# A change to a kernel

A Trainium2 kernel in raw Bass. Each change is traced through the code before it is run; then its result is given, and at the end why.

## The inputs

From the reference program:

~~~python
D_MODEL = 1024
BATCH = 1
SEQ = 512
DEPTH = 2
CHUNK = 64
HEAD_DIM = 64
A_HEADS = 8
A_LEFT_CHUNKS = 8
A_BAND = (A_LEFT_CHUNKS + 1) * CHUNK
REL_CLIP = 128
A_WIDTH = A_HEADS * HEAD_DIM
B_HEADS = 8
B_KV_HEADS = 2
B_WINDOW = 128
B_LEFT_CHUNKS = B_WINDOW // CHUNK - 1
B_BAND = (B_LEFT_CHUNKS + 1) * CHUNK
B_WIDTH = B_HEADS * HEAD_DIM
B_KV_WIDTH = B_KV_HEADS * HEAD_DIM
N_BRANCHES = 2
IN_COLS = 3 * A_WIDTH + B_WIDTH + 2 * B_KV_WIDTH + N_BRANCHES * D_MODEL
D_FF = 2816
N_EXPERTS = 8
TOP_K = 2
D_FF_EXPERT = 1408
N_DENSE = (DEPTH + 1) // 2
N_MOE = DEPTH // 2
EPS = 1e-6
NEG_INF = -1e30
kernel_name = "hybrid_chunk_relpos_swa_sink_moe"
_drawn_inputs = setup_inputs
def setup_inputs(seed: int = 0) -> dict:
    key = jax.random.key(seed)
    ks = jax.random.split(key, 20)
    def nrm(k, shape, scale):
        return jax.random.normal(k, shape, jnp.float32) * scale
    return {
        "x": nrm(ks[0], (BATCH, SEQ, D_MODEL), 1.0),
        "norm_mix": 1.0 + nrm(ks[1], (DEPTH, D_MODEL), 0.05),
        "w_in": nrm(ks[2], (DEPTH, D_MODEL, IN_COLS), D_MODEL ** -0.5),
        "b_gate": nrm(ks[3], (DEPTH, N_BRANCHES * D_MODEL), 0.1),
        "rel_bias": nrm(ks[4], (DEPTH, A_HEADS, 2 * REL_CLIP + 1), 0.1),
        "sinks": nrm(ks[5], (DEPTH, B_HEADS), 0.5),
        "w_branch_a": nrm(ks[6], (DEPTH, A_WIDTH, D_MODEL), A_WIDTH ** -0.5),
        "w_branch_b": nrm(ks[7], (DEPTH, B_WIDTH, D_MODEL), B_WIDTH ** -0.5),
        "w_out": nrm(ks[8], (DEPTH, D_MODEL, D_MODEL), D_MODEL ** -0.5),
        "norm_ffn": 1.0 + nrm(ks[9], (DEPTH, D_MODEL), 0.05),
        "ffn_w_gate": nrm(ks[10], (N_DENSE, D_MODEL, D_FF), D_MODEL ** -0.5),
        "ffn_w_up": nrm(ks[11], (N_DENSE, D_MODEL, D_FF), D_MODEL ** -0.5),
        "ffn_w_down": nrm(ks[12], (N_DENSE, D_FF, D_MODEL), D_FF ** -0.5),
        "w_router": nrm(ks[13], (N_MOE, D_MODEL, N_EXPERTS), D_MODEL ** -0.5),
        "moe_w_gate": nrm(ks[14], (N_MOE, N_EXPERTS, D_MODEL, D_FF_EXPERT), D_MODEL ** -0.5),
        "moe_w_up": nrm(ks[15], (N_MOE, N_EXPERTS, D_MODEL, D_FF_EXPERT), D_MODEL ** -0.5),
        "moe_w_down": nrm(ks[16], (N_MOE, N_EXPERTS, D_FF_EXPERT, D_MODEL), D_FF_EXPERT ** -0.5),
        "norm_final": 1.0 + nrm(ks[17], (D_MODEL,), 0.05),
    }
def setup_inputs(seed=0):
    import zlib
    import numpy as np
    out = dict(_drawn_inputs(seed))
    spreads = {}
    factors = {'b_gate': 3.989, 'rel_bias': 2.921, 'sinks': 3.804}
    for name, (base, spread) in spreads.items():
        noise = np.random.default_rng([zlib.crc32(name.encode()), seed]).standard_normal(out[name].shape)
        drawn = base * np.exp(spread * noise) if base else spread * noise
        out[name] = __import__('jax').numpy.asarray(drawn.astype(out[name].dtype))
    for name, factor in factors.items():
        out[name] = (out[name] * factor).astype(out[name].dtype)
    return out
~~~

## The kernel

This version passes the check below. Parts that the changes do not touch are left out, as marked.

~~~python
from contextlib import ExitStack
import concourse.bass as bass
from concourse import mybir
F32 = mybir.dt.float32
F32R = mybir.dt.float32r
BF16 = mybir.dt.bfloat16
U32 = mybir.dt.uint32
I32 = mybir.dt.int32
ALU = mybir.AluOpType
ACT = mybir.ActivationFunctionType
AX = mybir.AxisListType
P = 128
D = 1024
T = 512
DEPTH = 2
KD = D // P
TT = T // P
HEADS = 8
HD = 64
D_FF = 2816
KF = D_FF // P
REL = 128
EPS = 1e-6
SCALE = HD ** -0.5
MASKED = -1e30
UNIT = 8 * P
RAW = 4
SPL = 2
N_PROJ, N_V, N_GATE, N_BR, N_OUT = 13, 5, 16, 8, 8
# ... lines 30 to 34 left out
N_GU = 2 * KF
DOWN_TILES = (8, 8, 6)
N_DOWN = 3 * KD
N_FFN = N_GU + N_DOWN
# ... lines 39 to 44 stand in the diff
KFE = D_FFE // P
CHUNKS = (4, 4, 3)
M_RAW, M_SPL = 7, 5
M_UNITS = 8 * len(CHUNKS) + KFE
# ... lines 49 to 53 left out
def build_kernel(nc, xT, g_mix, w_in, b_gate, rel_ext, sinks, w_a, w_b, w_out, g_ffn, w_gu, w_down, w_router,
                 moe_gu, moe_down, g_ffn_row, g_final_row, out):
    ctx = ExitStack()
    with ctx:
        def sb(name, shape, dt=F32, where=ctx):
            return where.enter_context(nc.sbuf_tensor(name, shape, dt))
        def sem(name):
            return ctx.enter_context(nc.semaphore(name))
# ... lines 62 to 68 stand in the diff
        h_hi = sb("h_hi", [P, KD, T], F32R, dense)
        h_lo = sb("h_lo", [P, KD, T], F32R, dense)
        raw = sb("raw", [P, RAW, UNIT], F32, dense)
        w_hi = sb("w_hi", [P, SPL, UNIT], F32R, dense)
        w_lo = sb("w_lo", [P, SPL, UNIT], F32R, dense)
        attn = ExitStack()
        gates = sb("gates", [P, N_GATE, T], F32, attn)
        kq_hi = sb("kq_hi", [P, N_PROJ, T], F32R, attn)
        kq_lo = sb("kq_lo", [P, N_PROJ, T], F32R, attn)
# ... lines 78 to 96 stand in the diff
        ffn = ExitStack()
        a_hi = sb("a_hi", [P, KF, T], F32R, ffn)
        a_lo = sb("a_lo", [P, KF, T], F32R, ffn)
        silu = sb("silu", [P, 2, T], F32, ffn)
# ... lines 101 to 106 left out
        x_rows = sb("x_rows", [P, TT, D], F32, routed)
        h_rows = sb("h_rows", [P, 2, D], F32, routed)
        g_row = sb("g_row", [P, D], F32, routed)
        rt = sb("rt", [P, 12, TT, EXPERTS], F32, routed)
        r1 = sb("r1", [P, 12, TT], F32, routed)
        picks = sb("picks", [P, TT, EXPERTS], BF16, routed)
        before = sb("before", [P, P], BF16, routed)
# ... lines 114 to 133 left out
        gf_row = h_rows[:, 0, :]
        h_dram = nc.dram_tensor("h_dram", [T + 1, D], F32, kind="Internal").ap()
        y_dram = nc.dram_tensor("y_dram", [2 * T, D], F32, kind="Internal").ap()
# ... lines 137 to 158 stand in the diff
        y_hi_ready, y_lo_ready = sem("y_hi_ready"), sem("y_lo_ready")
        gated, merged32, merged_hi, merged_lo = sem("gated"), sem("merged32"), sem("merged_hi"), sem("merged_lo")
        silu_ready, act_ready, a_hi_ready, a_lo_ready = sem("silu_ready"), sem("act_ready"), sem("a_hi_ready"), sem("a_lo_ready")
# ... lines 162 to 168 stand in the diff
        route_consts, route_step, picks_ready, ranks_ready = sem("route_consts"), sem("route_step"), sem("picks_ready"), sem("ranks_ready")
        pads_sent, places_ready, entries_sent, lists_in, counts_ready = sem("pads_sent"), sem("places_ready"), sem("entries_sent"), sem("lists_in"), sem("counts_ready")
# ... lines 171 to 183 left out
        N_SMALL = 7
# ... lines 185 to 191 left out
        UNITS = list(expert_units())
# ... lines 193 to 195 left out
        Y_BANKS = (6, 2)
# ... lines 197 to 200 left out
        def step(s):
            hh, qb = s // TT, s % TT
            if hh < HEADS:
                return dict(hh=hh, qb=qb, a=True, q=4 + hh // 2, k=hh // 2, rows=HD * (hh % 2), v=hh // 2,
                            k0=0, nk=(qb + 1) * P)
            j, g = (hh - HEADS) // 2, hh % 2
# ... lines 207 to 212 stand in the diff
        NORMS = 2 * DEPTH
        block = ctx.enter_context(nc.Block())
# ... lines 215 to 221 stand in the diff
            for layer in range(DEPTH):
                sp.dma_start(sink[:, layer, :], bass.AP(tensor=sinks.tensor, offset=layer * HEADS, ap=[[0, P], [1, HEADS]])).then_inc(small_in, 16)
                sp.dma_start(far[:, layer, :], bass.AP(tensor=rel_ext.tensor, offset=layer * HEADS * 384,
# ... lines 225 to 273 left out
            for t in range(TT):
                sp.wait_ge(out_ready, t + 1)
                sp.dma_start(out[t * P:(t + 1) * P, :], x_rows[:, t, :]).then_inc(out_sent, 16)
# ... lines 277 to 287 stand in the diff
                               pattern=[[1, P]], channel_multiplier=1).then_inc(consts, 1)
            pool.iota(alibi[:], [[-1, 2 * P]], base=2 * P - 1, channel_multiplier=-1,
                      allow_small_or_imprecise_dtypes=True).then_inc(const_step, 1)
            pool.wait_ge(const_step, 3)
            pool.memset(alibi[0:HD, 0:2 * HD], -MASKED).then_inc(const_step, 1)
            pool.wait_ge(const_step, 4)
            pool.memset(alibi[HD:P, 0:HD], -MASKED).then_inc(const_step, 1)
            pool.wait_ge(const_step, 5)
            pool.memset(alibi[HD:P, 3 * HD:4 * HD], -MASKED).then_inc(const_step, 1)
# ... lines 297 to 304 stand in the diff
            steps = [0]
# ... lines 306 to 380 left out
        def _(act_):
# ... lines 382 to 431 stand in the diff
                    n = n0 + U_V + u
                    if u < N_V:
                        A.wait_ge(unit_done, n + 1)
# ... lines 435 to 439 left out
                    if u >= 1:
                        i = layer * N_V + u - 1
                        A.wait_ge(vT_turned, i + 1)
                        A.activation(v_hi[:, :, (u - 1) * P:u * P],
# ... lines 444 to 456 stand in the diff
                        A.wait_ge(nmax_ready, s + 1)
                        c = s % 4
                        if not st["a"]:
                            A.activation(stat[:, 3, c:c + 1], sink[:, layer, st["head"]:st["head"] + 1], ACT.Exp,
                                         bias=stat[:, 1, c:c + 1]).then_inc(sink_exp, 1)
                        A.activation(probs[:, s % 2, 0:st["nk"]], ps[:, S_BANK + s % 2, 0:st["nk"]], ACT.Exp,
                                     bias=stat[:, 1, c:c + 1], accum_out=stat[:, 2, c:c + 1]).then_inc(exp_ready, 1)
                    if tick % TT == 1 and tick < STEPS - TT:
                        bias_split(layer * 2 * HEADS + tick // TT + 1)
                    if (tick - 4) in GATES_AT:
                        g = GATES_AT[tick - 4]
                        n = n0 + U_GATE + g
                        A.wait_ge(unit_done, n + 1)
# ... lines 470 to 481 stand in the diff
                    n = n0 + U_BR + 2 * i
                    A.wait_ge(unit_done, n + 1)
                    split_hi(n + 2)
                    A.wait_ge(unit_done, n + 2)
                    split_hi(n + 3)
                    for mm in range(2):
                        m = layer * KD + 2 * i + mm
# ... lines 489 to 494 stand in the diff
                    if layer == 0 or n + 2 <= last:
                        split_hi(n + 2)
                    square((norm_i + 1) * KD + u, u)
                root(norm_i + 1)
# ... lines 499 to 508 stand in the diff
                                A.wait_ge(act_ready, f - 1)
                            A.activation(silu[:, f % 2, :], ps[:, n % 2, :], ACT.Silu).then_inc(silu_ready, 1)
# ... lines 511 to 516 stand in the diff
                        if (u + 2) % 3 == 2 and u + 2 < N_DOWN:
                            split_hi(n + 2, DOWN_TILES[2] * P)
# ... lines 519 to 577 left out
            for t in range(TT):
# ... lines 579 to 581 left out
                A.activation(r1[:, 9, t:t + 1], r1[:, 8, t:t + 1], ACT.Sqrt, scale=1.0 / D, bias=eps[:, 0:1]).then_inc(root_ready, 1)
        @block.vector
# ... lines 584 to 591 stand in the diff
                V.wait_ge(squared, i + 1)
                if k == 0:
                    if i:
                        V.wait_ge(h32_ready, i)
                    V.tensor_copy(norm[:], ps[:, SQ_BANK + i % 2, :]).then_inc(summed, 1)
                else:
# ... lines 598 to 631 stand in the diff
                rms(norm_i, layer)
                for u in range(N_PROJ):
                    n = n0 + u
# ... lines 635 to 639 left out
                for u in range(N_V + 1):
                    if u < N_V:
                        split_lo(n0 + U_V + u + 2)
                    if u >= 1:
                        i = layer * N_V + u - 1
                        V.wait_ge(v_hi_ready, i + 1)
                        lo_of(v_lo[:, :, (u - 1) * P:u * P],
                              ps[:, T_BANK + i % 2, :].rearrange("p (t c) -> p t c", c=P),
                              v_hi[:, :, (u - 1) * P:u * P]).then_inc(v_lo_ready, 1)
                def bias_split(hh):
# ... lines 650 to 658 stand in the diff
                        V.wait_ge(scores_ready, s + 1)
                        if st["a"]:
                            V.tensor_reduce(stat[:, 1, c:c + 1], sc[:, 0:nk], AX.X, ALU.max, negate=True).then_inc(nmax_ready, 1)
# ... lines 662 to 666 left out
                    if 1 <= tick < STEPS + 1:
# ... lines 668 to 677 left out
                        V.tensor_scalar(t[:, 0:nk], t[:, 0:nk], stat[:, 5, c:c + 1], None, ALU.mult).then_inc(probs_ready, 1)
                    if 2 <= tick < STEPS + 2:
# ... lines 680 to 692 stand in the diff
                        V.wait_ge(y_hi_ready, H + 1)
                        lo_of(kq_lo[r:r + HD, st["q"], :], ps[r:r + HD, O_BANK + hh % 2, :],
                              kq_hi[r:r + HD, st["q"], :]).then_inc(y_lo_ready, 1)
# ... lines 696 to 752 left out
            def link(ins):
                steps[0] += 1
                ins.then_inc(route_step, 1)
# ... lines 756 to 763 stand in the diff
            link(V.tensor_copy(lg, ps[:, 2, :].rearrange("p (t c) -> p t c", c=P)[:, :, 0:EXPERTS]))
            def largest(values, chosen, top):
                link(V.tensor_reduce(top, values, AX.X, ALU.max))
# ... lines 767 to 795 left out
            for t in range(TT):
# ... lines 797 to 803 stand in the diff
                V.wait_ge(m_hi_ready, done + (u + 1))
                V.tensor_tensor(m_lo[:, u % M_SPL, 0:cols], m_raw[:, u % M_RAW, 0:cols],
                                m_hi[:, u % M_SPL, 0:cols].bitcast(F32), ALU.subtract).then_inc(m_lo_ready, 1)
# ... lines 807 to 842 left out
            for t in range(TT + 1):
# ... lines 844 to 850 left out
                if t >= 1:
# ... lines 852 to 854 left out
                    V.scalar_tensor_tensor(out=x_rows[:, t - 1, :], in0=x_rows[:, t - 1, :], scalar=r1[:, 6, t - 1:t],
                                           in1=gf_row, op0=ALU.mult, op1=ALU.mult).then_inc(out_ready, 1)
        @block.tensor
        def _(E):
# ... lines 859 to 876 stand in the diff
                if i >= 2:
                    E.wait_ge(v_lo_ready, i - 1)
# ... lines 879 to 900 stand in the diff
                    n = n0 + U_V + u
                    if u < N_V:
# ... lines 903 to 906 left out
                        x_unit(n, n % 2).then_inc(unit_done, 1)
                    if u >= 1:
# ... lines 909 to 915 stand in the diff
                        if tick % 4 == 0 and half == 0:
                            unit_ready(n)
# ... lines 918 to 933 left out
                    if tick < STEPS:
                        s, st = layer * STEPS + tick, step(tick)
                        r, k0, nk, qb = st["rows"], st["k0"], st["nk"], st["qb"]
                        H = layer * 2 * HEADS + st["hh"]
                        if s >= 2:
# ... lines 939 to 975 stand in the diff
                E.wait_ge(drained_act, (layer + 1) * N_GATE)
# ... lines 977 to 987 left out
                for u in range(N_OUT):
# ... lines 989 to 994 left out
                    for k in range(KD):
                        if u == 0 and k >= KD - 2:
                            E.wait_ge(merged_lo, layer * KD + k + 1)
                        mm = tile_products(n, k, T_BANK + n % 2, h_hi[:, k, :], h_lo[:, k, :], k == 0, k == KD - 1)
                    mm.then_inc(unit_done, 1)
# ... lines 1000 to 1017 stand in the diff
                    for u in range(N_DOWN):
                        n = FFN_START + N_GU + u
                        m, part = u // 3, u % 3
# ... lines 1021 to 1030 left out
            def turn_x(t):
                if t:
                    E.wait_ge(x_copied, t)
                for k in range(KD):
                    tr = E.transpose(ps[:, k // 4, (k % 4) * P:(k % 4 + 1) * P], xs[:, k, t * P:(t + 1) * P], ident[:])
# ... lines 1036 to 1045 stand in the diff
                mm = tile_products(U_ROUTER, k, 6, h_hi[:, k, :], h_lo[:, k, :], k == 0, k == KD - 1)
            mm.then_inc(unit_done, 1)
            E.wait_ge(logits_ready, 1)
            for t in range(TT):
                tr = E.transpose(ps[:, 2, t * P:(t + 1) * P], logits_T[:, t * P:(t + 1) * P], ident[:])
# ... lines 1051 to 1058 left out
            for b in range(TT):
                mm = E.matmul(ps[:, 3, 64:64 + EXPERTS], all_ones[:], picks[:, b, :], start=b == 0, stop=b == TT - 1)
# ... lines 1061 to 1067 stand in the diff
                    if sl and k % 4 == 0:
                        E.wait_ge(xt_lo_ready, done + (k // 4 + 1))
                    tr = E.transpose(ps[:, k // 4, (k % 4) * P:(k % 4 + 1) * P], xg[:, sl, k * P:(k + 1) * P], ident[:])
# ... lines 1071 to 1140 left out
    A, Bw = 512, 512
    w_in = np.asarray(i["w_in"])
    o = np.cumsum([0, 512, 512, 512, 512, 128, 128, 2048])
    cols = lambda a, n: np.arange(a, a + n)
# ... lines 1145 to 1165 left out
        xT=f(x.T.reshape(8, 128, 512).transpose(1, 0, 2)),
# ... lines 1167 to 1190 left out
~~~

## The check

Each version is built for the chip and then run in the instruction-level simulator with its race detector on. The run must end, and the outputs must be finite and agree with the reference within bounds. A version can fail by a data race, a semaphore race, a deadlock, NaN or inf, wrong values, a read of memory that it has not written, or a refusal by the build. The simulator fills memory that was never written with NaN and refuses most reads of bytes that still belong to an earlier tile.

## Change 1, to the kernel above

~~~diff
--- before.py
+++ after.py
@@ -39,6 +39,7 @@
 MIX_START = (0, N_MIX + N_FFN)
 FFN_START = N_MIX
 STEPS = 2 * HEADS * TT
+PT_BLOCKS = 10
 U_ROUTER = MIX_START[1] + N_MIX
 EXPERTS = 8
 D_FFE = 1408
@@ -62,7 +63,12 @@
         norm = sb("norm", [P, T])
         ident = sb("ident", [P, P])
         ones = sb("ones", [P, P])
+        mean_of = sb("mean_of", [P, 1])
+        warm = sb("warm", [P, 1])
+        idle = sb("idle", [P, P], BF16)
         eps = sb("eps", [P, 1])
+        root_ = sb("root_", [P, TT])
+        rinv = sb("rinv", [P, 2 * DEPTH, TT])
         gains = sb("gains", [P, 2 * DEPTH, KD])
         dense = ExitStack()
         xs = sb("xs", [P, KD, T], F32, dense)
@@ -78,19 +84,18 @@
         v_hi = sb("v_hi", [P, TT, N_V * P], F32R, attn)
         v_lo = sb("v_lo", [P, TT, N_V * P], F32R, attn)
         probs = sb("probs", [P, 2, T], F32, attn)
-        pT_hi = sb("pT_hi", [P, 2, T], F32R, attn)
-        pT_lo = sb("pT_lo", [P, 2, T], F32R, attn)
-        bias = sb("bias", [P, 2 * P], F32, attn)
+        pT_hi = sb("pT_hi", [P, PT_BLOCKS, P], F32R, attn)
+        pT_lo = sb("pT_lo", [P, PT_BLOCKS, P], F32R, attn)
+        bias = norm[:, 0:2 * P]
         bias_hi = sb("bias_hi", [P, 2, 2 * P], F32R, attn)
         bias_lo = sb("bias_lo", [P, 2, 2 * P], F32R, attn)
         flip = sb("flip", [P, P], F32, attn)
         flip_r = sb("flip_r", [P, P], F32R, attn)
-        far_hi = sb("far_hi", [P, DEPTH, HEADS], F32R, attn)
-        far_lo = sb("far_lo", [P, DEPTH, HEADS], F32R, attn)
         alibi = sb("alibi", [P, 2 * P], F32, attn)
         far = sb("far", [P, DEPTH, HEADS], F32, attn)
         sink = sb("sink", [P, DEPTH, HEADS], F32, attn)
         nsink = sb("nsink", [P, DEPTH, HEADS], F32, attn)
+        nfar = sb("nfar", [P, DEPTH, HEADS], F32, attn)
         bg = sb("bg", [P, DEPTH, N_GATE], F32, attn)
         stat = sb("stat", [P, 6, 4], F32, attn)
         attn.close()
@@ -137,22 +142,22 @@
         list_dram = nc.dram_tensor("list_dram", [P * LISTS, 2], U32, kind="Internal").ap()
         ps = ctx.enter_context(nc.psum_tensor("ps", [P, 8, T], F32))
         S_BANK, T_BANK, O_BANK, SUM_BANK = 2, 4, 6, 7
-        SQ_BANK, H32_BANK = 2, 4
+        SQ_BANK, H32_BANK, IDLE_BANK = 2, 4, 6
         raw_full = [sem(f"raw_full{i}") for i in range(RAW)]
         hi_ready, lo_ready = sem("hi_ready"), sem("lo_ready")
         unit_done = sem("unit_done")
         small_in = sem("small_in")
-        x_in = sem("x_in")
-        consts = sem("consts")
+        x_in = [sem(f"x_in{k}") for k in range(KD)]
+        basics, consts = sem("basics"), sem("consts")
         const_step = sem("const_step")
         drained_act, drained_dve = sem("drained_act"), sem("drained_dve")
         x_updated, squared, summed = sem("x_updated"), sem("squared"), sem("summed")
-        sum_bcast, rms_base, rms_ready = sem("sum_bcast"), sem("rms_base"), sem("rms_ready")
+        mean_ready, norm_root, rinv_ready, diag_ready, rinv_spread = (sem(n) for n in ("mean_ready", "norm_root", "rinv_ready", "diag_ready", "rinv_spread"))
         h32_ready, h_hi_ready, h_lo_ready = sem("h32_ready"), sem("h_hi_ready"), sem("h_lo_ready")
         kq_hi_ready = sem("kq_hi_ready")
         vT_copied, vT_turned, v_hi_ready, v_lo_ready = sem("vT_copied"), sem("vT_turned"), sem("v_hi_ready"), sem("v_lo_ready")
         bias_in, bias_masked, bias_hi_ready, bias_lo_ready = sem("bias_in"), sem("bias_masked"), sem("bias_hi_ready"), sem("bias_lo_ready")
-        far_hi_ready, flip_ready = sem("far_hi_ready"), sem("flip_ready")
+        flip_ready = sem("flip_ready")
         scores_ready, max_ready, nmax_ready = sem("scores_ready"), sem("max_ready"), sem("nmax_ready")
         sink_exp, exp_ready, denom, rcp_ready, probs_ready = sem("sink_exp"), sem("exp_ready"), sem("denom"), sem("rcp_ready"), sem("probs_ready")
         pT_ready, pT_hi_ready, pT_lo_ready, pv_done = sem("pT_ready"), sem("pT_hi_ready"), sem("pT_lo_ready"), sem("pv_done")
@@ -162,7 +167,6 @@
         out_sent = sem("out_sent")
         m_full = [sem(f"m_full{i}") for i in range(M_RAW)]
         m_hi_ready, m_lo_ready, m_done = sem("m_hi_ready"), sem("m_lo_ready"), sem("m_done")
-        rinv_turned, rinv_ready = sem("rinv_turned"), sem("rinv_ready")
         x_turned, x_copied = sem("x_turned"), sem("x_copied")
         logits_ready, logits_turned = sem("logits_ready"), sem("logits_turned")
         gap_ready, gap_exp = sem("gap_ready"), sem("gap_exp")
@@ -207,6 +211,28 @@
             k0 = max(qb - 1, 0) * P
             return dict(hh=hh, qb=qb, a=False, q=8 + j, k=12, rows=HD * g, v=4, head=j + 4 * g,
                         k0=k0, nk=(qb + 1) * P - k0)
+        def own_blocks(s):
+            st = step(s)
+            nb, q = st["nk"] // P, s % 2
+            if st["qb"] < 2:
+                return slice(q, q + 7 * (nb - 1) + 1, 7)
+            b = 2 + 2 * (st["k0"] // P - (0 if st["a"] else 1)) + q
+            return slice(b, b + 2 * (nb - 1) + 1, 2)
+        def pair_products(p):
+            if p % 2 == 0:
+                return [(0, 0, 0, 2), (1, 8, 1, 1)]
+            if step(2 * p)["a"]:
+                return [(0, 2, 2, 2), (1, 4, 2, 2), (2, 6, 2, 2), (3, 9, 3, 1)]
+            return [(2, 4, 2, 2), (1, 2, 2, 1), (3, 7, 3, 1)]
+        THIRD = (MIX_START[0] + 2, MIX_START[1] + 2, FFN_START + 2)
+        def split_of(n, c0, c1):
+            if n not in THIRD:
+                return w_hi[:, n % SPL, c0:c1], w_lo[:, n % SPL, c0:c1]
+            if n == FFN_START + 2:
+                parts = a_hi[:, KF - 2:KF, :], a_lo[:, KF - 2:KF, :]
+            else:
+                parts = gates[:, 0:2, :].bitcast(F32R), gates[:, 2:4, :].bitcast(F32R)
+            return tuple(a.rearrange("p g t -> p (g t)")[:, c0:c1] for a in parts)
         def branch_banks(i):
             return (2, 4) if i % 2 == 0 else (6, 0)
         GATES_AT = {4 * g: g for g in range(N_GATE)}
@@ -215,7 +241,7 @@
         @block.sync
         def _(sp):
             for k in range(KD):
-                sp.dma_start(xs[:, k, :], xT[:, k, :]).then_inc(x_in, 16)
+                sp.dma_start(xs[:, k, :], xT[:, k, :]).then_inc(x_in[k], 16)
             sp.dma_start(gains[:, 0:DEPTH, :], g_mix).then_inc(small_in, 16)
             sp.dma_start(gains[:, DEPTH:2 * DEPTH, :], g_ffn).then_inc(small_in, 16)
             sp.dma_start(bg[:], b_gate).then_inc(small_in, 16)
@@ -277,11 +303,14 @@
             sp.wait_ge(out_sent, 16 * TT)
         @block.gpsimd
         def _(pool):
+            pool.memset(idle[:], 0.0)
+            pool.memset(eps[:], EPS).then_inc(basics, 1)
             pool.memset(ident[:], 0.0).then_inc(const_step, 1)
-            pool.memset(ones[:], 1.0 / D).then_inc(consts, 1)
+            pool.memset(ones[:], 1.0)
+            pool.memset(mean_of[:], 1.0 / D).then_inc(basics, 1)
             pool.wait_ge(const_step, 1)
             pool.affine_select(out=ident[:], in_=ident[:], compare_op=ALU.not_equal, fill=1.0, base=0,
-                               pattern=[[-1, P]], channel_multiplier=1).then_inc(consts, 1)
+                               pattern=[[-1, P]], channel_multiplier=1).then_inc(basics, 1)
             pool.memset(flip[:], 0.0).then_inc(const_step, 1)
             pool.wait_ge(const_step, 2)
             pool.affine_select(out=flip[:], in_=flip[:], compare_op=ALU.not_equal, fill=1.0, base=1 - P,
@@ -297,8 +326,10 @@
             pool.wait_ge(const_step, 6)
             pool.sem_inc(consts, 1)
             for i in range(DEPTH * HEADS):
-                if i:
+                if i % HEADS:
                     pool.wait_ge(bias_lo_ready, i)
+                else:
+                    pool.wait_ge(h_lo_ready, (2 * (i // HEADS) + 1) * KD)
                 pool.dma_start(bias[:], bass.AP(tensor=rel_ext.tensor, offset=i * 384, ap=[[1, P], [1, 2 * P]])).then_inc(bias_in, 16)
                 pool.wait_ge(bias_in, 16 * (i + 1))
                 pool.memset(bias[HD:P, 3 * HD:4 * HD], MASKED).then_inc(bias_masked, 1)
@@ -382,50 +413,57 @@
             A = act_
             def split_hi(n, cols=UNIT):
                 A.wait_ge(raw_full[n % RAW], 16 * (n // RAW + 1))
-                if n >= SPL:
+                if n >= SPL and n not in THIRD:
                     A.wait_ge(unit_done, n - SPL + 1)
-                A.activation(w_hi[:, n % SPL, 0:cols], raw[:, n % RAW, 0:cols], ACT.Copy).then_inc(hi_ready, 1)
+                A.activation(split_of(n, 0, cols)[0], raw[:, n % RAW, 0:cols], ACT.Copy).then_inc(hi_ready, 1)
             def square(i, k):
                 if i < KD:
-                    A.wait_ge(x_in, 16 * KD)
+                    A.wait_ge(x_in[k], 16)
                 else:
                     A.wait_ge(x_updated, i - KD + 1)
                 if i >= 2:
                     A.wait_ge(summed, i - 1)
                 A.activation(ps[:, SQ_BANK + i % 2, :], xs[:, k, :], ACT.Square).then_inc(squared, 1)
+            def warm_root():
+                A.activation(warm[:], eps[:], ACT.Sqrt)
             def root(j):
-                A.wait_ge(sum_bcast, j + 1)
-                A.activation(norm[:], ps[:, SUM_BANK, :], ACT.Sqrt, bias=eps[:, 0:1]).then_inc(rms_base, 1)
+                A.wait_ge(mean_ready, j + 1)
+                A.activation(root_[:], ps[:, SUM_BANK, 0:TT], ACT.Sqrt, bias=eps[:, 0:1]).then_inc(norm_root, 1)
             def bias_split(H):
                 layer, hh = H // (2 * HEADS), H % (2 * HEADS)
                 if H >= 2:
                     A.wait_ge(scores_ready, TT * (H - 1))
                 if hh < HEADS:
                     A.wait_ge(bias_masked, layer * HEADS + hh + 1)
-                    A.activation(bias_hi[:, H % 2, :], bias[:], ACT.Copy).then_inc(bias_hi_ready, 1)
+                    A.activation(bias_hi[:, H % 2, :], bias, ACT.Identity, bias=nfar[:, layer, hh:hh + 1]).then_inc(bias_hi_ready, 1)
                 else:
                     A.activation(bias_hi[:, H % 2, :], alibi[:], ACT.Copy,
                                  scale=-2.0 ** -(step(TT * hh)["head"] + 1)).then_inc(bias_hi_ready, 1)
             def h_split(i):
                 A.wait_ge(h32_ready, i + 1)
                 A.activation(h_hi[:, i % KD, :], ps[:, H32_BANK + i % 2, :], ACT.Copy).then_inc(h_hi_ready, 1)
-            split_hi(0)
-            split_hi(1)
-            A.wait_ge(consts, 6)
-            A.activation(flip_r[:], flip[:], ACT.Copy).then_inc(flip_ready, 1)
-            A.activation(far_hi[:], far[:], ACT.Copy).then_inc(far_hi_ready, 1)
+            A.wait_ge(basics, 1)
+            warm_root()
             for k in range(KD):
                 square(k, k)
             for layer in range(DEPTH):
                 n0 = MIX_START[layer]
                 norm_i = 2 * layer
                 root(norm_i)
+                if layer == 0:
+                    split_hi(0)
+                    split_hi(1)
                 for k in range(KD):
                     h_split(norm_i * KD + k)
+                split_hi(n0 + 2)
+                if layer == 0:
+                    A.wait_ge(consts, 4)
+                    A.activation(flip_r[:], flip[:], ACT.Copy).then_inc(flip_ready, 1)
                 for u in range(N_PROJ):
                     n = n0 + u
                     A.wait_ge(unit_done, n + 1)
-                    split_hi(n + 2)
+                    if u:
+                        split_hi(n + 2)
                     A.activation(kq_hi[:, u, :], ps[:, n % 2, :], ACT.Copy,
                                  scale=SCALE if 4 <= u < 12 else 1.0).then_inc(kq_hi_ready, 1)
                 for u in range(N_V + 1):
@@ -444,13 +482,14 @@
                                      ps[:, T_BANK + i % 2, :].rearrange("p (t c) -> p t c", c=P),
                                      ACT.Copy).then_inc(v_hi_ready, 1)
                 bias_split(layer * 2 * HEADS)
-                for tick in range(STEPS + 4):
+                for tick in range(STEPS + 5):
                     if 2 <= tick < STEPS + 2:
                         s, st = layer * STEPS + tick - 2, step(tick - 2)
                         A.wait_ge(pT_ready, s + 1)
-                        if s >= 2:
-                            A.wait_ge(pv_done, s - 1)
-                        A.activation(pT_hi[:, s % 2, 0:st["nk"]], ps[:, T_BANK + s % 2, 0:st["nk"]],
+                        if s >= 4:
+                            A.wait_ge(pv_done, s // 2 - 1)
+                        A.activation(pT_hi[:, own_blocks(tick - 2), :],
+                                     ps[:, T_BANK + s % 2, 0:st["nk"]].rearrange("p (b c) -> p b c", c=P),
                                      ACT.Copy).then_inc(pT_hi_ready, 1)
                     if tick < STEPS:
                         s, st = layer * STEPS + tick, step(tick)
@@ -470,12 +509,12 @@
                         split_hi(n + 2)
                         A.activation(gates[:, g, :], ps[:, n % 2, :], ACT.Tanh, scale=0.5,
                                      bias=bg[:, layer, g:g + 1]).then_inc(drained_act, 1)
-                    if tick >= 7 and (tick - 7) % 4 == 0:
-                        hh = (tick - 7) // 4
+                    if tick >= 8 and tick % 4 == 0:
+                        hh = (tick - 8) // 4
                         H = layer * 2 * HEADS + hh
                         st = step(4 * hh)
                         r = st["rows"]
-                        A.wait_ge(pv_done, 4 * (H + 1))
+                        A.wait_ge(pv_done, 2 * (H + 1))
                         A.activation(kq_hi[r:r + HD, st["q"], :], ps[r:r + HD, O_BANK + hh % 2, :],
                                      ACT.Copy).then_inc(y_hi_ready, 1)
                 for i in range(N_BR // 2):
@@ -489,6 +528,7 @@
                         A.wait_ge(merged32, m + 1)
                         A.activation(h_hi[:, 2 * i + mm, :], probs[:, 0, :], ACT.Copy, scale=0.5).then_inc(merged_hi, 1)
                 last = n0 + N_MIX
+                warm_root()
                 for u in range(N_OUT):
                     n = n0 + U_OUT + u
                     A.wait_ge(unit_done, n + 1)
@@ -499,10 +539,12 @@
                 for k in range(KD):
                     h_split((norm_i + 1) * KD + k)
                 if layer == 0:
+                    split_hi(FFN_START + 2)
                     for u in range(N_GU):
                         n = FFN_START + u
                         A.wait_ge(unit_done, n + 1)
-                        split_hi(n + 2)
+                        if u:
+                            split_hi(n + 2)
                         f = u // 2
                         if u % 2 == 0:
                             if f >= 2:
@@ -511,6 +553,7 @@
                         else:
                             A.wait_ge(act_ready, f + 1)
                             A.activation(a_hi[:, f, :], act[:, f % 2, :], ACT.Copy).then_inc(a_hi_ready, 1)
+                    warm_root()
                     for u in range(N_DOWN):
                         n = FFN_START + N_GU + u
                         A.wait_ge(unit_done, n + 1)
@@ -584,8 +627,8 @@
         def _(V):
             def split_lo(n, cols=UNIT):
                 V.wait_ge(hi_ready, n + 1)
-                V.tensor_tensor(w_lo[:, n % SPL, 0:cols], raw[:, n % RAW, 0:cols],
-                                w_hi[:, n % SPL, 0:cols].bitcast(F32), ALU.subtract).then_inc(lo_ready, 1)
+                hi, lo = split_of(n, 0, cols)
+                V.tensor_tensor(lo, raw[:, n % RAW, 0:cols], hi.bitcast(F32), ALU.subtract).then_inc(lo_ready, 1)
             def lo_of(out, full, hi):
                 return V.tensor_tensor(out, full, hi.bitcast(F32), ALU.subtract)
             def sum_squares(i, k):
@@ -598,34 +641,38 @@
                     V.wait_ge(summed, i)
                     V.tensor_tensor(norm[:], norm[:], ps[:, SQ_BANK + i % 2, :], ALU.add).then_inc(summed, 1)
             def rms(j, gi):
-                V.wait_ge(rms_base, j + 1)
-                V.reciprocal(norm[:], norm[:]).then_inc(rms_ready, 1)
-                V.wait_ge(rms_ready, j + 1)
+                V.wait_ge(norm_root, j + 1)
+                V.reciprocal(rinv[:, j, :], root_[:]).then_inc(rinv_ready, 1)
+                V.wait_ge(rinv_ready, j + 1)
+                V.tensor_tensor(norm[:].rearrange("p (t c) -> p t c", c=P), ident[:].unsqueeze(1).to_broadcast([P, TT, P]),
+                                rinv[:, j, :].unsqueeze(2).to_broadcast([P, TT, P]), ALU.mult).then_inc(diag_ready, 1)
+                if j == 0:
+                    split_lo(0)
+                    split_lo(1)
+                V.wait_ge(rinv_spread, j + 1)
                 for k in range(KD + 1):
                     i = j * KD + k
                     if k < KD:
                         if k >= 2:
                             V.wait_ge(h_lo_ready, i - 1)
                         V.scalar_tensor_tensor(out=ps[:, H32_BANK + i % 2, :], in0=xs[:, k, :],
-                                               scalar=gains[:, gi, k:k + 1], in1=norm[:],
+                                               scalar=gains[:, gi, k:k + 1], in1=ps[:, SUM_BANK, :],
                                                op0=ALU.mult, op1=ALU.mult).then_inc(h32_ready, 1)
                     if k >= 1:
                         V.wait_ge(h_hi_ready, i)
                         lo_of(h_lo[:, k - 1, :], ps[:, H32_BANK + (i - 1) % 2, :], h_hi[:, k - 1, :]).then_inc(h_lo_ready, 1)
-            V.wait_ge(small_in, 16 * N_SMALL)
-            V.memset(eps[:], EPS)
-            V.tensor_scalar(bg[:], bg[:], 0.5, None, ALU.mult)
-            V.tensor_scalar(nsink[:], sink[:], -1.0, None, ALU.mult).then_inc(consts, 1)
-            V.wait_ge(consts, 5)
-            V.scalar_tensor_tensor(out=alibi[:], in0=alibi[:], scalar=-1.0, in1=alibi[:], op0=ALU.mult,
-                                   op1=ALU.max).then_inc(consts, 1)
-            V.wait_ge(consts, 6)
-            V.wait_ge(far_hi_ready, 1)
-            lo_of(far_lo[:], far[:], far_hi[:]).then_inc(far_hi_ready, 1)
-            split_lo(0)
-            split_lo(1)
+            def small_consts():
+                V.wait_ge(small_in, 16 * N_SMALL)
+                V.tensor_scalar(bg[:], bg[:], 0.5, None, ALU.mult)
+                V.tensor_scalar(nfar[:], far[:], -1.0, None, ALU.mult)
+                V.tensor_scalar(nsink[:], sink[:], -1.0, None, ALU.mult).then_inc(consts, 1)
+                V.wait_ge(consts, 3)
+                V.scalar_tensor_tensor(out=alibi[:], in0=alibi[:], scalar=-1.0, in1=alibi[:], op0=ALU.mult,
+                                       op1=ALU.max).then_inc(consts, 1)
+                V.wait_ge(consts, 4)
             for k in range(KD):
                 sum_squares(k, k)
+            small_consts()
             for layer in range(DEPTH):
                 n0 = MIX_START[layer]
                 norm_i = 2 * layer
@@ -650,9 +697,11 @@
                     if hh < HEADS:
                         H = layer * 2 * HEADS + hh
                         V.wait_ge(bias_hi_ready, H + 1)
-                        lo_of(bias_lo[:, H % 2, :], bias[:], bias_hi[:, H % 2, :]).then_inc(bias_lo_ready, 1)
+                        V.scalar_tensor_tensor(out=bias_lo[:, H % 2, :], in0=bias, scalar=nfar[:, layer, hh:hh + 1],
+                                               in1=bias_hi[:, H % 2, :].bitcast(F32), op0=ALU.add,
+                                               op1=ALU.subtract).then_inc(bias_lo_ready, 1)
                 bias_split(0)
-                for tick in range(STEPS + 4):
+                for tick in range(STEPS + 5):
                     if tick < STEPS:
                         s, st = layer * STEPS + tick, step(tick)
                         c, nk, sc = s % 4, st["nk"], ps[:, S_BANK + s % 2, :]
@@ -680,13 +729,15 @@
                         s, st = layer * STEPS + tick - 2, step(tick - 2)
                         nk = st["nk"]
                         V.wait_ge(pT_hi_ready, s + 1)
-                        lo_of(pT_lo[:, s % 2, 0:nk], ps[:, T_BANK + s % 2, 0:nk], pT_hi[:, s % 2, 0:nk]).then_inc(pT_lo_ready, 1)
+                        mine = own_blocks(tick - 2)
+                        lo_of(pT_lo[:, mine, :], ps[:, T_BANK + s % 2, 0:nk].rearrange("p (b c) -> p b c", c=P),
+                              pT_hi[:, mine, :]).then_inc(pT_lo_ready, 1)
                     if tick % TT == 1 and tick < STEPS - TT:
                         bias_split(tick // TT + 1)
                     if (tick - 4) in GATES_AT:
                         split_lo(n0 + U_GATE + GATES_AT[tick - 4] + 2)
-                    if tick >= 7 and (tick - 7) % 4 == 0:
-                        hh = (tick - 7) // 4
+                    if tick >= 8 and tick % 4 == 0:
+                        hh = (tick - 8) // 4
                         H = layer * 2 * HEADS + hh
                         st = step(4 * hh)
                         r = st["rows"]
@@ -756,8 +807,6 @@
                 V.wait_ge(route_step, steps[0])
             def each(a):
                 return a.unsqueeze(2).to_broadcast([P, TT, EXPERTS])
-            V.wait_ge(rinv_turned, 1)
-            link(V.tensor_copy(r1[:, 7, :], ps[:, 7, :].rearrange("p (t c) -> p t c", c=P)[:, :, 0]))
             V.wait_ge(route_consts, 1)
             rank8, twice_e, lg, hit, key, first_, rest, second, posn, step_, dest = (rt[:, j, :, :] for j in range(11))
             V.wait_ge(logits_turned, 1)
@@ -797,7 +846,7 @@
                 V.wait_ge(x_copied, t + 1)
                 if t >= 2:
                     V.wait_ge(h_row_sent[t % 2], 16 * (2 if t % 2 == 0 else 1))
-                V.scalar_tensor_tensor(out=h_rows[:, t % 2, :], in0=x_rows[:, t, :], scalar=r1[:, 7, t:t + 1], in1=g_row[:],
+                V.scalar_tensor_tensor(out=h_rows[:, t % 2, :], in0=x_rows[:, t, :], scalar=rinv[:, 3, t:t + 1], in1=g_row[:],
                                        op0=ALU.mult, op1=ALU.mult).then_inc(h_row_ready, 1)
             def expert_lo(done, u):
                 cols = UNITS[u % M_UNITS][3]
@@ -859,18 +908,38 @@
             def unit_ready(n):
                 E.wait_ge(lo_ready, n + 1)
             def tile_products(n, i, bank, hi, lo, first, final):
-                wh, wl = w_hi[:, n % SPL, i * P:(i + 1) * P], w_lo[:, n % SPL, i * P:(i + 1) * P]
+                wh, wl = split_of(n, i * P, (i + 1) * P)
                 E.matmul(ps[:, bank, :], wh, hi, start=first, stop=False)
                 E.matmul(ps[:, bank, :], wh, lo, start=False, stop=False)
                 return E.matmul(ps[:, bank, :], wl, hi, start=False, stop=final)
+            def keep_warm(n):
+                for _ in range(n):
+                    E.matmul(ps[:, IDLE_BANK, :], idle[:], idle[:].unsqueeze(1).to_broadcast([P, TT, P]), start=True, stop=True)
             def mean_square(j):
+                if j == 0:
+                    E.wait_ge(summed, 3)
+                keep_warm(16)
                 E.wait_ge(summed, (j + 1) * KD)
-                E.matmul(ps[:, SUM_BANK, :], ones[:], norm[:], start=True, stop=True).then_inc(sum_bcast, 1)
+                for t in range(TT):
+                    mm = E.matmul(ps[:, SUM_BANK, t:t + 1], norm[:, t * P:(t + 1) * P], mean_of[:], start=True, stop=True)
+                mm.then_inc(mean_ready, 1)
+                keep_warm(4)
+                E.wait_ge(diag_ready, j + 1)
+                E.matmul(ps[:, SUM_BANK, :], ones[:], norm[:], start=True, stop=True).then_inc(rinv_spread, 1)
+                keep_warm(9)
             def x_unit(n, bank, k0=0, k1=KD, first_of=None):
                 unit_ready(n)
                 for k in range(k0, k1):
                     mm = tile_products(n, k, bank, h_hi[:, k, :], h_lo[:, k, :], k == 0, k == KD - 1)
                 return mm
+            def first_units(n, j):
+                unit_ready(n + 1)
+                for k in range(KD):
+                    E.wait_ge(h_lo_ready, j * KD + k + 1)
+                    for v in (n, n + 1):
+                        mm = tile_products(v, k, v % 2, h_hi[:, k, :], h_lo[:, k, :], k == 0, k == KD - 1)
+                        if k == KD - 1:
+                            mm.then_inc(unit_done, 1)
             def turn_v(layer, u):
                 i = layer * N_V + u
                 E.wait_ge(vT_copied, i + 1)
@@ -879,22 +948,18 @@
                 for t in range(TT):
                     tr = E.transpose(ps[:, T_BANK + i % 2, t * P:(t + 1) * P], probs[:, i % 2, t * P:(t + 1) * P], ident[:])
                 tr.then_inc(vT_turned, 1)
-            E.wait_ge(consts, 6)
-            E.wait_ge(flip_ready, 1)
-            E.wait_ge(far_hi_ready, 2)
+            E.wait_ge(basics, 3)
             mean_square(0)
             for layer in range(DEPTH):
                 n0 = MIX_START[layer]
                 norm_i = 2 * layer
                 dve0 = layer * N_PROJ
-                for u in range(N_PROJ):
+                first_units(n0, norm_i)
+                for u in range(2, N_PROJ):
                     n = n0 + u
-                    if u >= 2:
-                        E.wait_ge(drained_dve, dve0 + u - 1)
+                    E.wait_ge(drained_dve, dve0 + u - 1)
                     unit_ready(n)
                     for k in range(KD):
-                        if u == 0:
-                            E.wait_ge(h_lo_ready, norm_i * KD + k + 1)
                         mm = tile_products(n, k, n % 2, h_hi[:, k, :], h_lo[:, k, :], k == 0, k == KD - 1)
                     mm.then_inc(unit_done, 1)
                 for u in range(N_V + 1):
@@ -909,7 +974,8 @@
                         turn_v(layer, u - 1)
                 E.wait_ge(v_lo_ready, layer * N_V + N_V)
                 E.wait_ge(drained_dve, dve0 + N_PROJ)
-                for tick in range(STEPS + 3):
+                E.wait_ge(flip_ready, 1)
+                for tick in range(STEPS + 4):
                     def gate_part(half):
                         g = tick // 4
                         n = n0 + U_GATE + g
@@ -939,37 +1005,39 @@
                             E.wait_ge(exp_ready, s - 1)
                         near = min(nk, 2 * P)
                         out = ps[:, S_BANK + s % 2, 0:nk]
-                        E.wait_ge(bias_hi_ready, H + 1)
-                        E.matmul(out[:, nk - near:nk], flip_r[:], bias_hi[:, H % 2, 2 * P - near:2 * P], start=True, stop=False)
-                        if st["a"]:
-                            E.wait_ge(bias_lo_ready, layer * HEADS + st["hh"] + 1)
-                            E.matmul(out[:, nk - near:nk], flip_r[:], bias_lo[:, H % 2, 2 * P - near:2 * P], start=False, stop=False)
-                            if nk > near:
-                                for part in (far_hi, far_lo):
-                                    E.matmul(out[:, 0:nk - near], flip_r[:],
-                                             part[:, layer, st["hh"]:st["hh"] + 1].to_broadcast([P, nk - near]), start=False, stop=False)
                         q_hi = kq_hi[r:r + HD, st["q"], qb * P:(qb + 1) * P]
                         q_lo = kq_lo[r:r + HD, st["q"], qb * P:(qb + 1) * P]
                         k_hi = kq_hi[r:r + HD, st["k"], k0:k0 + nk]
                         k_lo = kq_lo[r:r + HD, st["k"], k0:k0 + nk]
-                        E.matmul(out, q_hi, k_hi, start=False, stop=False)
+                        E.matmul(out, q_hi, k_hi, start=True, stop=False)
+                        E.wait_ge(bias_hi_ready, H + 1)
+                        E.matmul(out[:, nk - near:nk], flip_r[:], bias_hi[:, H % 2, 2 * P - near:2 * P], start=False, stop=False)
+                        if st["a"]:
+                            E.wait_ge(bias_lo_ready, layer * HEADS + st["hh"] + 1)
+                            E.matmul(out[:, nk - near:nk], flip_r[:], bias_lo[:, H % 2, 2 * P - near:2 * P], start=False, stop=False)
                         E.matmul(out, q_hi, k_lo, start=False, stop=False)
                         E.matmul(out, q_lo, k_hi, start=False, stop=True).then_inc(scores_ready, 1)
                         gate_part(0)
-                    if 3 <= tick:
-                        s, st = layer * STEPS + tick - 3, step(tick - 3)
-                        hh, qb, nb = st["hh"], st["qb"], st["nk"] // P
-                        E.wait_ge(pT_lo_ready, s + 1)
-                        if qb == 0 and hh >= 2:
-                            E.wait_ge(y_lo_ready, layer * 2 * HEADS + hh - 1)
-                        out = ps[:, O_BANK + hh % 2, qb * P:(qb + 1) * P]
-                        for b in range(nb):
-                            kt, vc = st["k0"] // P + b, slice(st["v"] * P, (st["v"] + 1) * P)
-                            p_hi, p_lo = pT_hi[:, s % 2, b * P:(b + 1) * P], pT_lo[:, s % 2, b * P:(b + 1) * P]
-                            E.matmul(out, v_hi[:, kt, vc], p_hi, start=b == 0, stop=False)
-                            E.matmul(out, v_hi[:, kt, vc], p_lo, start=False, stop=False)
-                            mm = E.matmul(out, v_lo[:, kt, vc], p_hi, start=False, stop=b == nb - 1)
-                        mm.then_inc(pv_done, 1)
+                    if 4 <= tick:
+                        pair, half = (tick - 4) // 2, tick % 2
+                        p = layer * STEPS // 2 + pair
+                        hh = pair // 2
+                        v = step(2 * pair)["v"]
+                        products = pair_products(pair)
+                        if half == 0:
+                            E.wait_ge(pT_lo_ready, 2 * p + 2)
+                            if pair % 2 == 0 and hh >= 2:
+                                E.wait_ge(y_lo_ready, layer * 2 * HEADS + hh - 1)
+                        vc = slice(v * P, (v + 1) * P)
+                        for j, (kt, b, q, nq) in enumerate(products):
+                            if (j >= len(products) // 2) == (half == 1):
+                                out = ps[:, O_BANK + hh % 2, q * P:(q + nq) * P]
+                                p_hi, p_lo = (part[:, b:b + nq, :].rearrange("p b c -> p (b c)") for part in (pT_hi, pT_lo))
+                                E.matmul(out, v_hi[:, kt, vc], p_hi, start=j == 0, stop=False)
+                                E.matmul(out, v_hi[:, kt, vc], p_lo, start=False, stop=False)
+                                mm = E.matmul(out, v_lo[:, kt, vc], p_hi, start=False, stop=j == len(products) - 1)
+                        if half == 1:
+                            mm.then_inc(pv_done, 1)
                     if tick < STEPS:
                         gate_part(1)
                 E.wait_ge(y_lo_ready, (layer + 1) * 2 * HEADS)
@@ -1000,18 +1068,16 @@
                 mean_square(norm_i + 1)
                 if layer == 0:
                     E.wait_ge(x_updated, KD)
-                    for u in range(N_GU):
+                    first_units(FFN_START, 1)
+                    for u in range(2, N_GU):
                         n = FFN_START + u
                         unit_ready(n)
                         f = u // 2
-                        if f >= 1:
-                            if u % 2 == 0:
-                                E.wait_ge(silu_ready, f)
-                            else:
-                                E.wait_ge(act_ready, f)
+                        if u % 2 == 0:
+                            E.wait_ge(silu_ready, f)
+                        else:
+                            E.wait_ge(act_ready, f)
                         for k in range(KD):
-                            if u == 0:
-                                E.wait_ge(h_lo_ready, KD + k + 1)
                             mm = tile_products(n, k, n % 2, h_hi[:, k, :], h_lo[:, k, :], k == 0, k == KD - 1)
                         mm.then_inc(unit_done, 1)
                     E.wait_ge(act_ready, KF)
@@ -1036,10 +1102,6 @@
                 tr.then_inc(x_turned, 1)
             E.sem_inc(at_turned, SLOTS)
             turn_x(0)
-            E.wait_ge(rms_ready, 4)
-            for t in range(TT):
-                tr = E.transpose(ps[:, 7, t * P:(t + 1) * P], norm[:, t * P:(t + 1) * P], ident[:])
-            tr.then_inc(rinv_turned, 1)
             unit_ready(U_ROUTER)
             for k in range(KD):
                 E.wait_ge(h_lo_ready, 3 * KD + k + 1)
@@ -1061,7 +1123,6 @@
             mm.then_inc(ranks_ready, 1)
             E.wait_ge(counts_ready, 1)
             E.wait_ge(x_copied, TT)
-            E.wait_ge(rinv_turned, 1)
             def turn_rows(done, sl, p16):
                 E.wait_ge(xg_in[sl], p16)
                 for k in range(KD):
~~~

### Trace

1. Hunks in diff order.
 - `PT_BLOCKS = 10`.
 - New `mean_of`, `warm`, `idle`, `root_`, `rinv`.
 - `pT_hi/lo` become ten 128-column blocks, `bias` aliases `norm[:, 0:256]`, `far_hi/lo` go, `nfar` comes.
 - `IDLE_BANK` 6, `x_in` per k, `basics` split from `consts`, new norm semaphores, `rinv_turned` gone.
 - Helpers `own_blocks`, `pair_products`, `split_of`.
 - Pool constants and the guard of the bias DMA.
 - ACT: `root`, shifted bias, third-unit split, PV lag, `warm_root`.
 - DVE: `rms` through a diagonal, `small_consts`, `bias_lo`, `rinv[:, 3]` in routing.
 - PE: `keep_warm`, `mean_square`, `first_units`, score order, paired PV, `rinv` transposes removed.

2. Space, bytes per partition. Base: 2048 + 512 + 512 + 4 + 4 + 256 + 4 + 16 + 64 + 128 = 3548. Dense: 5 x 16384 = 81920. Attn: gates 32768, kq 53248, v 20480, probs 4096, pT 10240, bias_hi/lo 4096, flips and alibi 2048, small 480, together 127456. The sum is 212924. The Trainium skill's SBUF page gives about 208 KiB usable, 212992, so 68 bytes remain. Rounding the five sub-32-byte-multiple tensors (`mean_of`, `warm`, `eps`, `root_`) up to 32 would add 100 and exceed it by 32; there are in fact four such tensors. The printed lines show no such rounding for raw tensors. It fits as summed, with a residual risk. The routed total has omitted lines.

3. `basics`: eps 1, `mean_of` 2, ident 3, all Pool. ACT waits 1 before reading `eps`; PE waits 3, which also covers `idle` and `ones` issued before. `consts`: flip 1, `sem_inc` 2, DVE nsink 3, alibi 4. DVE waits 3 then 4, ACT waits 4. `const_step` still reaches 6 from unchanged lines. DVE reads `ident` after `norm_root`, which follows `mean_ready` and PE's wait. These counts close.

4. Norm arithmetic. `matmul(ps[:, 7, t:t+1], norm[:, t*P..], mean_of)` puts the mean of token c on partition c. ACT takes the root, DVE the reciprocal, waits `rinv_ready`, and writes diag(rinv) into `norm`. `ones` is now 1.0, so ones.T @ diag broadcasts rinv[c] to all partitions. DVE then reads xs from SBUF and bank 7 from PSUM: one PSUM tensor, legal. The diagonal write follows PE's norm reads through `mean_ready`, `norm_root`; the spread write follows ACT's read of bank 7 through `diag_ready`. No gap.

5. Does the bias DMA overwrite a live `norm`? i=0 waits `h_lo_ready` 8, i=8 waits 24. Norm j=2 ends at 24. Those follow `rinv_spread`, so PE has read the diagonal. Other i wait `bias_lo_ready` i. The next DVE write of `norm` comes after DVE waited each `bias_hi_ready` and did its own bias read. Closed by these waits and, for DVE's own bias read, by `unit_done`, which PE raises after its wait for `bias_lo_ready` and DVE awaits.

6. Bias values. Near columns get bias - far; the far columns lose their constant far term, so each A row is shifted by -far as a whole and softmax is unchanged. B heads, which have sinks, take the alibi branch untouched. The low part is `(bias + nfar) - bias_hi`, matching ACT's input. The first score matmul covers all nk with start=True, the partial bias matmuls then add. Correct.

7. Third units. For n=2 the target is gates 0:2 and 2:4, 1024 columns each. ACT's tanh rewrites gates only after later `unit_done`. Unit 3 waits `unit_done` 2, unit 4 waits 3; slots 1 and 0 are free then. `hi_ready` order stays 0,1,2,3 since u=0 skips its split. FFN_START+2 uses a_hi/a_lo 20:22, rewritten at f=20, long after that unit. Their bytes overlap layer 0's kq_hi and v_hi, whose PE reads precede the norm. Layer 1 gates overlap a_hi blocks, read before the final down unit. Ordered.

8. `first_units` waits `lo_ready` n+2, supplied inside `rms` for layer 0 (`split_lo(0)`, `split_lo(1)` before `rinv_spread`), while ACT splits them after `root(0)`. PE reaches the spread independently, so no cycle. It increments n then n+1 at k=7; banks 0 and 1 are separate.

9. pT layout. A: qb0 block 0; qb1 blocks 1,8; qb2 blocks 2,4,6; qb3 blocks 3,5,7,9. Products (0,0,0,2),(1,8,1,1) and (0,2),(1,4),(2,6),(3,9,3,1) name exactly these. B: qb2 has k0=P, blocks 2,4 for kt 1,2; qb3 has k0=2P, blocks 5,7 for kt 2,3. Products (2,4,2,2),(1,2,2,1),(3,7,3,1) match. The j=0 product spans both query blocks, so start=True initialises every column. The odd pair's start clears the even pair's bits, but the Trainium skill's PSUM page says bits are cleared and not data, and that group is finished.

10. PV schedule. PE at tick 4 needs `pT_lo_ready` 2, made at tick 3. Pair p' ends at tick 2p'+5. ACT's s=4 (tick 6) waits `pv_done` 1, given at tick 5. s=64 in layer 1 waits 31, already past. Even pairs use 0,1,8, odd pairs 2-7,9, so reuse is from pair p-2: covered. hh=0 evacuates at tick 8 with `pv_done` 2 from tick 7; hh=15 at tick 68, last of range(69), after pair 31 at 67. PE's wait at tick 12 (hh=2) for `y_lo_ready` 1 comes from tick 8. No cycle.

11. Bank 6 under `keep_warm`. For norms 1 and 3, branch reads of banks 6/7 precede `merged_lo`, which PE awaited, and the out units use banks 4/5. For norm 2 the down bank lies in omitted lines. Later PE use of bank 6 is on its own queue with start=True. The warm operand is bf16, [P,4,128] against a 512-wide output; the element counts agree, and no printed rule rejects the differing rank.

12. Routing. `rinv[:, 3, t]` is written by DVE and awaited at `rinv_ready` 4; removing PE's transposes removes only bank 7 use. `link` counts are taken dynamically. PE's router still waits each `h_lo_ready`.

13. The riskiest new access is `bias` inside `norm`, closed by `pool.wait_ge(h_lo_ready, (2 * (i // HEADS) + 1) * KD)`. Remaining doubt lies in the 68-byte space margin, the down bank and the warm matmul's shape. No fault follows from printed lines; a pass is expected.

Verdict before the run: it passes the check (chance of passing: 74 in 100).

### Result

The version was refused by the build.

~~~text
AssertionError: ran out of SBUF while allocating tensor bg (dt.float32[128, 2, 16]); need 128B, have 32B (base=229312, top=229344)
  line 1249, in kernel: build_kernel(nc, moe_gu=(moe_gu[0][0], moe_gu[0][1], moe_gu[1]), out=out, **ap)
  line 99, in build_kernel: bg = sb("bg", [P, DEPTH, N_GATE], F32, attn)
  line 60, in sb: return where.enter_context(nc.sbuf_tensor(name, shape, dt))
~~~

## Trying a fix

The message puts bg at base 229312 under top 229344: 32 bytes are free, 128 are needed, and stat (96) still follows. The shortage is 192 bytes per partition. Step 2 ended at 68 spare bytes by discounting padding; rounding mean_of, warm, eps and root_ to 32 each adds 100, and the base carries about 128 more. The change sets it off: pT_hi/pT_lo grow by 2048, small tensors and idle add 416, nfar adds 64, while bias and far_hi/far_lo return only 1152. A repair must free at least 192 bytes. flip holds 512 and serves only until ACT builds flip_r; probs, also F32, is first written later, likely by ACT's left-out V copy. Placing flip there keeps every new buffer, and an ACT wait on flip_ready separates the read from the reuse.

~~~diff
--- before.py
+++ after.py
@@ -90,5 +90,5 @@
         bias_hi = sb("bias_hi", [P, 2, 2 * P], F32R, attn)
         bias_lo = sb("bias_lo", [P, 2, 2 * P], F32R, attn)
-        flip = sb("flip", [P, P], F32, attn)
+        flip = probs[:, 0, 0:P]
         flip_r = sb("flip_r", [P, P], F32R, attn)
         alibi = sb("alibi", [P, 2 * P], F32, attn)
@@ -460,4 +460,5 @@
                     A.wait_ge(consts, 4)
                     A.activation(flip_r[:], flip[:], ACT.Copy).then_inc(flip_ready, 1)
+                    A.wait_ge(flip_ready, 1)
                 for u in range(N_PROJ):
                     n = n0 + u
~~~

Freeing 512 bytes covers the missing 192 and leaves 320. Pool's writes of flip precede ACT's wait for consts 4, and ACT's new wait precedes its projections and V copies, so probs is reused safely. flip_r and alibi still lie beyond their earlier offsets, so the FFN overlay should not newly reach them. The risks left are the routed space total in left-out lines, the warm matmul's shape and hidden bank uses. Chance of passing: 66 in 100.

The patched version was refused by the build.

~~~text
DOES NOT COMPILE: [INTERNAL_ERROR] [NCC_INLA001] Unhandled exception with message: === BIR verification failed ===
Reason: Instruction output is consumed by FP32r matmult I-7079 but is not rounded to FP32r
Instruction: I-1739
Opcode: Activation
Instruction Source: (Activation: I-1739)Source Kernel "kernel:"File "kernel.py",line 511
Output index: 0
Argument AP:
Access Pattern: [[8192,128],[1,512]]
Offset: 0
Memory Location: {gates}@SB<0,102080>(128x32768)#Internal DebugInfo: <gates||[128, 16, 512]>
[cut]
~~~

### A second try, on top of the first

The first fault is gone: allocation now completes, and a fault it hid shows. Activation I-1739 (line 511) writes 512 elements per partition at offset 0 of gates, with the 8192-element row of [P, 16, 512]: the tanh into gates[:, 0, :], plain F32. FP32r matmult I-7079 consumes that place unrounded. The change's split_of makes gates[:, 0:2, :] and gates[:, 2:4, :] F32R by bitcast, and tile_products reads them for unit n0 + 2. The ACT and DVE splits rewrite them first, but the verifier likely ties the matmul to the earlier tanh too; the message is cut. A repair can use 1024 columns per part of a tensor that only F32R writers touch. Eight blocks of pT_hi and of pT_lo supply exactly that. a_hi and a_lo, used for FFN_START + 2, are F32R already.

~~~diff
--- before.py
+++ after.py
@@ -232,5 +232,5 @@
                 parts = a_hi[:, KF - 2:KF, :], a_lo[:, KF - 2:KF, :]
             else:
-                parts = gates[:, 0:2, :].bitcast(F32R), gates[:, 2:4, :].bitcast(F32R)
+                parts = pT_hi[:, 0:8, :], pT_lo[:, 0:8, :]
             return tuple(a.rearrange("p g t -> p (g t)")[:, c0:c1] for a in parts)
         def branch_banks(i):
~~~

Every write to pT_hi and pT_lo now has an F32R output. Layer 0's unit 2 finishes before tick 2 refills them, since ACT waits for its unit_done; in layer 1 ACT has already waited for pv_done 32, so the old blocks are read. No space is added. Other faults may still be hidden: the cut message names one instruction, and races, the warm matmul and left-out bank uses have not been exercised. Chance of passing: 70 in 100.

The patched version passed the check.

The build now accepts the space and the operands, and the simulator finds no fault; nothing was run on a chip. Both faults are cured, the ten-block `pT` layout is kept, and no part of the change is given up; only the places of `flip` and of the third unit's split move. The first try guessed at the left-out V copy. No run tested the added `flip_ready` wait alone. `gates[:, 0, 0:P]`, F32 and first written in printed lines by the tanh, could hold `flip` too.

## Why change 1 failed

Two build rules decide the case. Raw tensors that are live at once must fit together with their likely rounding to 32 B; the old kernel had 1184 B spare by that count and the messages' offsets. An activation's output in a tensor that an FP32r matmul reads must be rounded to F32R, as the message has it. The refusal names the tanh, whose output is F32, and not ACT's split, whose output is `bitcast` to F32R; by the printed code the split rewrites those columns before the matmul, and the build refused all the same. The old kernel's `split_hi` and `split_lo` wrote every unit into `w_hi` and `w_lo`, both F32R.

On a chip. The build refuses this version, so no program exists and nothing reaches a chip.

The trace in hindsight. Step 2's byte sum, 212924, is correct, but it took "about 208 KiB" as exactly 212992 and accepted a 68-byte margin. It computed the danger itself, that rounding "would add 100 and exceed it by 32", then set it aside because "The printed lines show no such rounding for raw tensors". That absence was no evidence of tight packing. The reserves at the two ends could not be read from the code, but the rounding risk could.

Step 7 missed the second fault. It checked when ACT's tanh rewrites `gates` and found the order sound, but did not ask about dtype: `gates` is F32, the tanh writes it unrounded, and `split_of` hands the same columns to a matmul as F32R.

The final step listed the margin as a doubt, yet called the `bias` alias the riskiest access. The arithmetic put the space first. Its "No fault follows from printed lines" does not hold either: the F32 tanh and the `bitcast` in `split_of` are both printed.

To carry over. When a change adds or enlarges SBUF tensors in a nearly full raw kernel, total the bytes both exact and rounded to 32 per tensor. A margin that the rounding or a small reserve consumes, against a limit known only approximately, should count as a likely refusal by the build. When a buffer is borrowed for FP32r operands, check the dtype of its other writers as well as their order.
